# A change to a kernel

A Trainium2 kernel in Tile. Each change is traced through the code before it is run; then its result is given, and at the end why.

## The inputs

From the reference program:

~~~python
D_MODEL = 1024
BATCH = 1
SEQ = 128
DEPTH = 2
DEC_BATCH = 1
DEC_SEQ = 512
PAST_LEN = 128
GRID_W = 64
N_EVEN = (DEPTH + 1) // 2
N_ODD = DEPTH // 2
N_DIR = 2
CONV_W = D_MODEL
CONV_TAPS = 3
WKV_W = D_MODEL
WKV_HEAD_DIM = 64
WKV_HEADS = WKV_W // WKV_HEAD_DIM
DECAY_RANK = 64
ICLR_RANK = 64
GN_EPS = 64e-5
GLA_HEADS = 4
GLA_DK_TOTAL = D_MODEL // 2
GLA_DV_TOTAL = D_MODEL
GLA_DK = GLA_DK_TOTAL // GLA_HEADS
GLA_DV = GLA_DV_TOTAL // GLA_HEADS
GLA_GATE_RANK = 16
GLA_GATE_NORM = 16.0
GLA_CHUNK = 64
EVEN_IN = 4 * CONV_W + 4 * WKV_W
ODD_IN = 2 * GLA_DK_TOTAL + 2 * GLA_DV_TOTAL
EVEN_SPLITS = [CONV_W, 2 * CONV_W, 3 * CONV_W, 4 * CONV_W, 4 * CONV_W + WKV_W, 4 * CONV_W + 2 * WKV_W, 4 * CONV_W + 3 * WKV_W]
ODD_SPLITS = [GLA_DK_TOTAL, 2 * GLA_DK_TOTAL, 2 * GLA_DK_TOTAL + GLA_DV_TOTAL]
NORM_EPS = 1e-6
kernel_name = 'bidir_conv_rwkv7_gla_diffusion_step'
~~~

The reference program's inputs, by name, type and shape:

~~~text
x_prompt: float32 [1, 128, 1024]
x_sample: float32 [1, 512, 1024]
state_wkv: float32 [1, 1, 2, 16, 64, 64]
state_gla: float32 [1, 1, 2, 4, 128, 256]
c: float32 [1, 1024]
c_ctx: float32 [1024]
norm_g: float32 [2, 1024]
ada_w: float32 [2, 1024, 3072]
ada_b: float32 [2, 3072]
final_g: float32 [1024]
e_w_in: float32 [1, 1024, 8192]
e_w_out: float32 [1, 2048, 1024]
conv_w: float32 [1, 3, 1024]
wkv_w0: float32 [1, 2, 1024]
wkv_w1: float32 [1, 2, 1024, 64]
wkv_w2: float32 [1, 2, 64, 1024]
wkv_a0: float32 [1, 2, 1024]
wkv_a1: float32 [1, 2, 1024, 64]
wkv_a2: float32 [1, 2, 64, 1024]
wkv_k_k: float32 [1, 1024]
wkv_k_a: float32 [1, 1024]
wkv_r_k: float32 [1, 16, 64]
wkv_ln_w: float32 [1, 1024]
wkv_ln_b: float32 [1, 1024]
o_w_in: float32 [1, 1024, 3072]
o_w_out: float32 [1, 1024, 1024]
gla_gk1: float32 [1, 2, 1024, 16]
gla_gk2: float32 [1, 2, 16, 512]
gla_gk_b: float32 [1, 2, 512]
gla_g_norm: float32 [1, 256]
~~~

## The kernel

This version passes the check below.

~~~python
import math
from contextlib import ExitStack
import concourse.bass as bass
import concourse.tile as tile
from concourse import mybir
from concourse._compat import with_exitstack
F32 = mybir.dt.float32
F32R = mybir.dt.float32r
AF = mybir.ActivationFunctionType
ALU = mybir.AluOpType
AX = mybir.AxisListType
PSUM = bass.MemoryType.PSUM
P = 128
D = 1024
KT = 8
TOK = 640
HT = 320
NCH = 20
C = 32
CW = math.exp(-0.5)
PCOLS = {}
_off = 0
for _n, _w in (("cc", 16), ("ng", 16), ("adab", 48), ("convw", 24), ("w0", 16), ("a0", 16),
               ("kk", 8), ("ka", 8), ("rk", 8), ("lnw", 8), ("lnb", 8), ("gkb", 8)):
    PCOLS[_n] = _off
    _off += _w
NPC = _off
CCOLS = {}
_off = 0
for _n, _w in (("id", 128), ("E", 32), ("mk", 128), ("sm", 322), ("hs", 2), ("bo", 128)
               ):
    CCOLS[_n] = _off
    _off += _w
NCC = _off
@with_exitstack
def tile_trunk(ctx, tc, A, O):
    nc = tc.nc
    V, S, G, T = nc.vector, nc.scalar, nc.gpsimd, nc.tensor
    def mm(*a, **kw):
        tc.keep_in_program_order(T.matmul(*a, **kw))
    def tr(*a, **kw):
        tc.keep_in_program_order(T.transpose(*a, **kw))
    def prio(x):
        tc.cur_priority = int(x)
    cst = ctx.enter_context(tc.tile_pool(name="cst", bufs=1))
    psM = ctx.enter_context(tc.tile_pool(name="psM", bufs=2, space=PSUM))
    psE = ctx.enter_context(ExitStack())
    psD = psE.enter_context(tc.tile_pool(name="psD", bufs=3, space=PSUM))
    psC = psE.enter_context(tc.tile_pool(name="psC", bufs=1, space=PSUM))
    def pd(name):
        return psD.tile([P, 512], F32, tag="d", name=name)
    def pm(name):
        return psM.tile([P, 512], F32, tag="m", name=name)
    drp = ctx.enter_context(tc.tile_pool(name="drp", bufs=1, space=bass.MemoryType.DRAM))
    oT = drp.tile([2 * D, TOK], F32, name="oT")
    con = cst.tile([P, NCC], F32, name="con")
    nc.sync.dma_start(con, A["consts"])
    prm = cst.tile([P, NPC], F32, name="prm")
    nc.sync.dma_start(prm, A["params"])
    def cc(n, w, o=0):
        return con[:, CCOLS[n] + o:CCOLS[n] + o + w]
    def pc(n, i, w=1):
        return prm[:, PCOLS[n] + i:PCOLS[n] + i + w]
    ident = cc("id", 128)
    der = cst.tile([P, 104], F32, name="der")
    V.tensor_scalar(der[:, 0:32], pc("w0", 0, 32), 0.5, None, op0=ALU.mult)
    V.tensor_scalar(der[:, 32:40], pc("ka", 0, 8), 0.5, None, op0=ALU.mult)
    V.tensor_scalar(der[:, 40:48], pc("ka", 0, 8), -0.5, 1.0, op0=ALU.mult, op1=ALU.add)
    V.tensor_scalar(der[:, 48:72], pc("rk", 0, 24), 0.5, None, op0=ALU.mult)
    V.tensor_scalar(der[:, 72:96], pc("convw", 0, 24), 0.5, None, op0=ALU.mult)
    cf = cst.tile([P, 16], F32, name="cf")
    cth = cst.tile([P, 16], F32, name="cth")
    S.activation(cth, pc("cc", 0, 16), AF.Tanh, scale=0.5)
    V.tensor_scalar(cth, cth, 0.5, 0.5, op0=ALU.mult, op1=ALU.add)
    V.tensor_tensor(cf, cth, pc("cc", 0, 16), op=ALU.mult)
    mhalf = cst.tile([P, 64], F32, name="mhalf")
    G.memset(mhalf, -0.5)
    mod = [cst.tile([P, 24, 2], F32, name=f"mod{l}") for l in range(2)]
    mul = [cst.tile([P, 8, 2], F32, name=f"mul{l}") for l in range(2)]
    e0 = ctx.enter_context(ExitStack())
    wp = e0.enter_context(tc.tile_pool(name="wp", bufs=1))
    hp_ = e0.enter_context(tc.tile_pool(name="hpool", bufs=1))
    def wraw(name):
        return wp.tile([P, 2, P], F32, tag="wraw", bufs=4, name=name)
    def ada(l, n):
        ps = pm(f"pada{l}_{n}")
        for q in range(4):
            w = wraw(f"wada{l}_{n}_{q}")
            nc.sync.dma_start(w, A["ada"][l, n, :, 2 * q:2 * q + 2])
            for k in range(2):
                kk = 2 * q + k
                T.matmul(ps[:, 0:2], w[:, k], cf[:, 2 * kk:2 * kk + 2], start=kk == 0, stop=kk == 7)
        V.tensor_tensor(mod[l][:, n], ps[:, 0:2], pc("adab", l * 24 + n).to_broadcast([P, 2]), op=ALU.add)
        if 8 <= n < 16:
            V.tensor_scalar(mul[l][:, n - 8], mod[l][:, n], 1.0, pc("ng", l * 8 + n - 8), op0=ALU.add, op1=ALU.mult)
    hh = hp_.tile([P, KT, TOK], F32R, name="hh")
    hl = hp_.tile([P, KT, TOK], F32R, name="hl")
    ex = e0.enter_context(ExitStack())
    xp = ex.enter_context(tc.tile_pool(name="xp", bufs=1))
    xt = xp.tile([P, 5, D], F32, name="xt")
    nc.scalar.dma_start(xt[:, 0], A["x_prompt"][0])
    nc.scalar.dma_start(xt[:, 1:5], A["x_sample"][0].rearrange("(t p) d -> p t d", p=P))
    ss = xp.tile([P, 5], F32, name="ss")
    rs = xp.tile([P, 5], F32, name="rs")
    for t in range(5):
        sq = xp.tile([P, D], F32, tag="sq", bufs=2, name=f"sq{t}")
        S.activation(sq, xt[:, t], AF.Square, accum_out=ss[:, t:t + 1])
    V.tensor_scalar(ss, ss, 1.0 / D, 1e-6, op0=ALU.mult, op1=ALU.add)
    G.tensor_tensor(rs, ss, mhalf[:, 0:5], op=ALU.pow)
    for t in range(5):
        V.tensor_scalar(xt[:, t], xt[:, t], rs[:, t:t + 1], None, op0=ALU.mult)
    for n in range(16):
        ada(0, n)
    for k in range(KT):
        pt = pd(f"pxT{k}")
        pt2 = pm(f"pxTp{k}")
        for t in range(5):
            o = pt[:, 128 * (t - 1):128 * t] if t else pt2[:, 0:128]
            T.transpose(o, xt[:, t, k * P:(k + 1) * P], ident)
        hf = xp.tile([P, TOK], F32, tag="hf", bufs=2, name=f"hf{k}")
        for (a, b, j) in ((0, 128, 0), (128, 640, 1)):
            src = pt[:, 0:512] if j else pt2[:, 0:128]
            V.tensor_scalar(hf[:, a:b], src, mul[0][:, k, j:j + 1], mod[0][:, k, j:j + 1], op0=ALU.mult, op1=ALU.add)
        S.activation(hh[:, k], hf, AF.Copy)
        V.tensor_tensor(hl[:, k], hf, hh[:, k].bitcast(F32), op=ALU.subtract)
    ex.close()
    def split_w(pool, w, bufs, name):
        hi = pool.tile(list(w.shape), F32R, tag="whi", bufs=bufs, name="wh_" + name)
        lo = pool.tile(list(w.shape), F32R, tag="wlo", bufs=bufs, name="wl_" + name)
        S.activation(hi, w, AF.Copy)
        G.tensor_tensor(lo, w, hi.bitcast(F32), op=ALU.subtract)
        return lo, hi
    def dense(src, name, evac):
        ws = []
        for q in range(4):
            w = wraw(f"wr_{name}_{q}")
            nc.sync.dma_start(w, src[:, 2 * q:2 * q + 2])
            ws.append(split_w(wp, w, 6, f"{name}_{q}"))
        for s in range(2):
            ps = pd(f"pd_{name}_{s}")
            t = slice(s * HT, (s + 1) * HT)
            for kk in range(KT):
                lo, hi = ws[kk // 2][0][:, kk % 2], ws[kk // 2][1][:, kk % 2]
                mm(ps[:, 0:HT], hi, hh[:, kk, t], start=kk == 0, stop=False)
                yield 134
                mm(ps[:, 0:HT], hi, hl[:, kk, t], start=False, stop=False)
                yield 134
                mm(ps[:, 0:HT], lo, hh[:, kk, t], start=False, stop=kk == KT - 1)
                if kk == KT - 1:
                    evac(ps[:, 0:HT], t)
                yield 134
    def run(g):
        for _ in g:
            pass
    def evac_act(dst, func=AF.Copy, **kw):
        return lambda ps, t: S.activation(dst[:, t], ps, func, **kw)
    def v2(t):
        return t.rearrange("p (s x) -> p s x", s=2)
    L0 = e0
    el = L0.enter_context(tc.tile_pool(name="el", bufs=1))
    wk = L0.enter_context(tc.tile_pool(name="wk", bufs=1))
    def et(tag, name, bufs=1):
        return el.tile([P, TOK], F32, tag=tag, bufs=bufs, name=name)
    hr1 = wk.tile([P, TOK], F32, name="hr1")
    ha1 = wk.tile([P, TOK], F32, name="ha1")
    run(dense(A["w1"], "w1", evac_act(hr1, AF.Tanh)))
    run(dense(A["a1"], "a1", evac_act(ha1)))
    Ai = wk.tile([P, C, C], F32, name="Ai")
    At = wk.tile([P, 240], F32, name="At")
    gst = wk.tile([P, 40], F32, name="gst")
    def lanes_of(s):
        r = [(0, 0, 4 + s), (1, 1, 19 - s)]
        if s < 4:
            r.append((2, 0, s))
        elif s >= 12:
            r.append((2, 1, 15 - s))
        return r
    adaq = [(0, n) for n in range(16, 24)] + [(1, n) for n in range(24)]
    def ada_next():
        ada(*adaq.pop(0))
    def conv_tile(j):
        y0 = et("cy", f"cy{j}")
        cv = et("cv", f"cv{j}")
        def u():
            yield from dense(A["ew"][j], f"u{j}", evac_act(y0))
        def gc():
            yield from dense(A["ew"][16 + j], f"gc{j}", lambda ps, t: V.tensor_tensor(y0[:, t], ps, y0[:, t], op=ALU.mult))
            w = [der[:, 72 + t * 8 + j:72 + t * 8 + j + 1] for t in range(3)]
            G.tensor_scalar(cv, y0, w[1], None, op0=ALU.mult)
            yr = y0.rearrange("p (r x) -> p r x", x=64)
            cr = cv.rearrange("p (r x) -> p r x", x=64)
            V.scalar_tensor_tensor(cr[:, :, 1:], yr[:, :, :-1], w[0], cr[:, :, 1:], op0=ALU.mult, op1=ALU.add)
            V.scalar_tensor_tensor(cr[:, :, :-1], yr[:, :, 1:], w[2], cr[:, :, :-1], op0=ALU.mult, op1=ALU.add)
            V.scalar_tensor_tensor(cv[:, 64:65], y0[:, 63:64], w[0], cv[:, 64:65], op0=ALU.mult, op1=ALU.add)
            V.scalar_tensor_tensor(cv[:, 63:64], y0[:, 64:65], w[2], cv[:, 63:64], op0=ALU.mult, op1=ALU.add)
        def gb():
            yield from dense(A["ew"][8 + j], f"gb{j}", lambda ps, t: V.tensor_tensor(cv[:, t], ps, cv[:, t], op=ALU.mult))
        def zc():
            def zev(ps, t):
                S.activation(y0[:, t], ps, AF.Tanh, scale=0.5)
                V.scalar_tensor_tensor(cv[:, t], y0[:, t], 1.0, cv[:, t], op0=ALU.add, op1=ALU.mult)
                V.tensor_tensor(cv[:, t], ps, cv[:, t], op=ALU.mult)
            yield from dense(A["ew"][24 + j], f"zc{j}", zev)
            G.dma_start(oT[j * P:(j + 1) * P], cv)
        return [u, gc, gb, zc]
    st = {}
    def p_k(hp):
        k = et("k", f"k{hp}")
        st[hp] = dict(k=k)
        yield from dense(A["ew"][40 + hp], f"k{hp}", evac_act(k))
    def p_r(hp):
        r = et("r", f"r{hp}")
        st[hp]["r"] = r
        yield from dense(A["ew"][32 + hp], f"r{hp}", evac_act(r))
    def p_v(hp):
        v = et("v", f"v{hp}", 2)
        st[hp]["v"] = v
        yield from dense(A["ew"][48 + hp], f"v{hp}", evac_act(v))
    def p_lr(hp):
        w2 = wp.tile([P, 2, P], F32, tag="w2", bufs=1, name=f"w2_{hp}")
        nc.sync.dma_start(w2[:, 0], A["w2"][:, hp * P:(hp + 1) * P])
        nc.sync.dma_start(w2[:, 1], A["a2"][:, hp * P:(hp + 1) * P])
        lw, ta = [], []
        for d in range(2):
            for (lst, i, src, boff, tg) in ((lw, 0, hr1, 0, "lw"), (ta, 1, ha1, 16, "ta")):
                o = et(f"{tg}{d}", f"{tg}{hp}_{d}")
                b = der[:, boff + d * 8 + hp:boff + d * 8 + hp + 1]
                for s in range(2):
                    ps = pm(f"plr{hp}_{d}_{tg}_{s}")
                    t = slice(s * HT, (s + 1) * HT)
                    mm(ps[:, 0:HT], w2[64 * d:64 * d + 64, i], src[64 * d:64 * d + 64, t], start=True, stop=True)
                    S.activation(o[:, t], ps[:, 0:HT], AF.Tanh, scale=0.5, bias=b)
                    yield 270
                lst.append(o)
        for d in range(2):
            G.tensor_scalar(lw[d], lw[d], -0.5 * CW, -0.5 * CW, op0=ALU.mult, op1=ALU.add)
            for t in (slice(0, HT), slice(HT, TOK)):
                m, x = cc("sm", HT, d), lw[d][:, t]
                if d == 1:
                    m, x = m[:, ::-1], x[:, ::-1]
                V.tensor_tensor_scan(x, m, x, 0.0, op0=ALU.mult, op1=ALU.add)
        st[hp].update(lw=lw, ta=ta)
    def p_kk(hp):
        k = st[hp]["k"]
        kk = et("kk", f"kk{hp}")
        st[hp]["kk"] = kk
        S.activation(kk, k, AF.Square, scale=pc("kk", hp))
        pss = pm(f"pss{hp}")
        for t in range(5):
            mm(pss[:, 2 * t:2 * t + 2], kk[:, t * P:(t + 1) * P], cc("hs", 2), start=True, stop=True)
        rn = el.tile([P, 10], F32, tag="rn", name=f"rn{hp}")
        V.tensor_scalar(rn, pss[:, 0:10], 1e-24, None, op0=ALU.max)
        G.tensor_tensor(rn, rn, mhalf[:, 0:10], op=ALU.pow)
        rnb = et("gn", f"rnb{hp}")
        V.tensor_copy(rnb.rearrange("p (a x) -> p a x", x=64), rn.unsqueeze(2).to_broadcast([P, 10, 64]))
        st[hp]["rnb"] = rnb
        yield 1000
    def p_kb(hp):
        k, kk, rnb = (st[hp][i] for i in ("k", "kk", "rnb"))
        for (t0, t1) in ((0, 3), (3, 5)):
            prb = pm(f"prb{hp}_{t0}")
            for t in range(t0, t1):
                tr(prb[:, (t - t0) * P:(t - t0 + 1) * P], rnb[:, t * P:(t + 1) * P], ident)
            u = slice(t0 * P, t1 * P)
            V.scalar_tensor_tensor(kk[:, u], k[:, u], pc("kk", hp), prb[:, 0:(t1 - t0) * P], op0=ALU.mult, op1=ALU.mult)
            yield 300
        q = st[hp]
        q["PC"] = wk.tile([P, 16, 3], F32, tag="PC", bufs=2, name=f"PC{hp}")
        q["ar"] = wk.tile([P, 2, NCH, 2, C], F32, tag="ar", bufs=2, name=f"ar{hp}")
        q["bk"] = wk.tile([P, 2, NCH, 2, C], F32, tag="bk", bufs=2, name=f"bk{hp}")
        q["G"] = wk.tile([P, 2, NCH, 2, C], F32, tag="G", bufs=2, name=f"G{hp}")
        q["W"] = wk.tile([P, 16, 3, 64], F32, tag="W", bufs=2, name=f"W{hp}")
    def v3(t, c0, c1):
        return t[:, c0 * C:c1 * C].rearrange("p (c x) -> p c x", x=C)
    def expand(hp, d, c0, c1):
        q = st[hp]
        r, k, kk, lw, ta = q["r"], q["k"], q["kk"], q["lw"][d], q["ta"][d]
        n, nt = c1 - c0, (c1 - c0) * C
        u = slice(c0 * C, c1 * C)
        nm = f"{hp}_{d}_{c0}"
        Pq = el.tile([P, 10 * C], F32, tag="Pq", bufs=1, name="Pq" + nm)
        iP = el.tile([P, 10 * C], F32, tag="iP", bufs=1, name="iP" + nm)
        S.activation(Pq, lw[:, u], AF.Exp)
        S.activation(iP, lw[:, u], AF.Exp, scale=-1.0)
        P3, kk3, r3 = v3(Pq, 0, n), v3(kk, c0, c1), v3(r, c0, c1)
        iP3, ta3, b13 = v3(iP, 0, n), v3(ta, c0, c1), v3(Pq, 0, n)
        PC, ar, bk = q["PC"], q["ar"][:, d, c0:c1], q["bk"][:, d, c0:c1]
        if d == 0:
            V.tensor_tensor(ar[:, :, 0, 1:], kk3[:, :, 1:], P3[:, :, :-1], op=ALU.mult)
            V.tensor_copy(ar[:, :, 0, 0:1], kk3[:, :, 0:1])
            end = P3[:, :, 31]
            if c0 == 0:
                V.tensor_copy(PC[:, 0:4, 2], end[:, 0:4])
                V.tensor_copy(PC[:, 0:6, 0], end[:, 4:10])
            else:
                V.tensor_copy(PC[:, 6:16, 0], end)
        else:
            V.tensor_tensor(ar[:, :, 0, :-1], kk3[:, :, :-1], P3[:, :, 1:], op=ALU.mult)
            V.tensor_copy(ar[:, :, 0, 31:32], kk3[:, :, 31:32])
            end = P3[:, :, 0]
            if c0 == 0:
                V.tensor_copy(PC[:, 12:16, 2], end[:, 0:4][:, ::-1])
                V.tensor_copy(PC[:, 10:16, 1], end[:, 4:10][:, ::-1])
            else:
                V.tensor_copy(PC[:, 0:10, 1], end[:, ::-1])
        V.tensor_tensor(ar[:, :, 1], r3, P3, op=ALU.mult)
        V.scalar_tensor_tensor(Pq, ta[:, u], 1.0, kk[:, u], op0=ALU.add, op1=ALU.mult)
        G.tensor_scalar(ta[:, u], ta[:, u], der[:, 32 + hp:33 + hp], der[:, 40 + hp:41 + hp], op0=ALU.mult, op1=ALU.add)
        V.scalar_tensor_tensor(bk[:, :, 0], b13, 0.5, iP3, op0=ALU.mult, op1=ALU.mult)
        V.tensor_tensor(ta[:, u], ta[:, u], k[:, u], op=ALU.mult)
        V.tensor_tensor(bk[:, :, 1], ta3, iP3, op=ALU.mult)
        for a0 in range(0, n, 5):
            ps = pm(f"pG{nm}_{a0}")
            for i in range(5):
                for h in range(2):
                    R = slice(64 * h, 64 * h + 64)
                    mm(ps[R, 64 * i:64 * i + 64], bk[R, a0 + i].rearrange("p a x -> p (a x)"),
                             ar[R, a0 + i].rearrange("p a x -> p (a x)"), start=True, stop=True)
            dst = q["G"][:, d, c0 + a0:c0 + a0 + 5].rearrange("p c a x -> p c (a x)")
            V.tensor_tensor(dst, ps[:, 0:320].rearrange("p (c x) -> p c x", x=64),
                            cc("mk", 64, 64 * d).unsqueeze(1).to_broadcast([P, 5, 64]), op=ALU.mult)
            yield 520
    def vrows(hp):
        q = st[hp]
        v, W = q["v"], q["W"]
        ps = pm(f"pVs{hp}")
        for t in range(4):
            tr(ps[:, P * t:P * t + P], v[:, (t + 1) * P:(t + 2) * P], ident)
        pv = ps.rearrange("p (t h x) -> p t h x", t=4, h=2)
        pp = pm(f"pVp{hp}")
        for c in range(4):
            tr(pp[0:32, P * c:P * c + P], v[:, c * C:(c + 1) * C], ident)
        pq = pp[0:32].rearrange("p (c h x) -> p c h x", c=4, h=2)
        for h in range(2):
            w = W[64 * h + 32:64 * h + 64]
            for i in range(4):
                S.activation(w[:, i:i + 13:4, 0], pv[32 * i:32 * i + 32, :, h], AF.Copy)
                S.activation(w[:, 3 - i:16 - i:4, 1][:, ::-1], pv[32 * i:32 * i + 32, :, h], AF.Copy)
            S.activation(w[:, 0:4, 2], pq[:, :, h], AF.Copy)
            S.activation(w[:, 12:16, 2][:, ::-1], pq[:, :, h], AF.Copy)
        yield 850
    def bonus(hp):
        q = st[hp]
        ta, r, v = q["ta"], q["r"], q["v"]
        V.tensor_tensor(ta[0], ta[0], ta[1], op=ALU.add)
        V.tensor_tensor(r, ta[0], r, op=ALU.mult)
        rkb = el.tile([P, P], F32, tag="rkb", name=f"rkb{hp}")
        V.tensor_scalar(rkb, cc("bo", 128), der[:, 48 + hp:49 + hp], None, op0=ALU.mult)
        bz = v
        for s in range(2):
            t = slice(s * HT, (s + 1) * HT)
            pb = pm(f"pbn{hp}_{s}")
            mm(pb[:, 0:HT], rkb, r[:, t], start=True, stop=True)
            V.tensor_tensor(bz[:, t], pb[:, 0:HT], v[:, t], op=ALU.mult)
            yield 540
        q["bz"] = bz
    def inv_a(hp):
        Gt = st[hp]["G"]
        gaf = Gt.rearrange("p d c a x -> p (d c a x)")
        for b in range(2):
            ps = pm(f"pA{hp}_{b}")
            for i in range(16):
                t = 16 * b + i
                for d in range(2):
                    for h in range(2):
                        o = t + 512 * d
                        mm(ps[64 * d + 32 * h:64 * d + 32 * h + 32, i * C:(i + 1) * C],
                                 gaf[64 * h:64 * h + 32, o:o + 64 * 31 + 1:64], cc("E", 32)[64 * h:64 * h + 32],
                                 start=True, stop=True)
            pA = ps.rearrange("p (t i) -> p t i", i=C)
            S.activation(Ai[0:64, 16 * b:16 * b + 16], pA[0:64], AF.Copy)
            S.activation(Ai[64:128, :, 16 * b:16 * b + 16], pA[64:128].rearrange("p t i -> p i t"), AF.Copy)
            yield 2100
        for i in range(1, C - 1):
            n = C - 1 - i
            tt = At[:, 0:n * i].rearrange("p (a b) -> p a b", b=i)
            V.tensor_tensor(tt, Ai[:, i + 1:, i:i + 1].to_broadcast([P, n, i]),
                            Ai[:, i:i + 1, 0:i].to_broadcast([P, n, i]), op=ALU.mult)
            V.tensor_tensor(Ai[:, i + 1:, 0:i], Ai[:, i + 1:, 0:i], tt, op=ALU.add)
        af = Ai.rearrange("p a b -> p (a b)")
        V.memset(af[:, 0:C * C:C + 1], 1.0)
    def inv_t(hp):
        Gt = st[hp]["G"]
        af = Ai.rearrange("p a b -> p (a b)")
        ps = pm(f"pTf{hp}")
        for g in range(8):
            tr(ps[:, 64 * g:64 * g + 64], af[0:64, g * 128:(g + 1) * 128], ident[0:64, 0:64])
        pv = ps.rearrange("p (t h c) -> p t h c", t=8, h=2)
        for i in range(4):
            for h in range(2):
                dst = Gt[64 * h:64 * h + 32, 0, :, 0, i::4].rearrange("p c t -> p t c")
                S.activation(dst, pv[32 * i:32 * i + 32, :, h, 0:20], AF.Copy)
        yield 430
        for b in range(4):
            ps = pm(f"pTb{hp}_{b}")
            for i in range(8):
                t = 8 * b + i
                tr(ps[0:32, 64 * i:64 * i + 64], af[64:128, t:t + 32 * 31 + 1:32], ident[64:128, 64:128])
            pv = ps[0:32].rearrange("p (t h c) -> p t h c", t=8, h=2)
            for h in range(2):
                dst = Gt[64 * h:64 * h + 32, 1, :, 0, 8 * b:8 * b + 8].rearrange("p c t -> p t c")
                S.activation(dst, pv[:, :, h, 12:32], AF.Copy)
            yield 430
    def chain_init(hp):
        X = wk.tile([P, 3, 64], F32, tag="X", bufs=2, name=f"X{hp}_i")
        nc.sync.dma_start(X[:, 0:2], A["swkv"][hp])
        G.memset(X[:, 2], 0.0)
        oac = wk.tile([P, NCH, 64], F32, tag="oac", bufs=2, name=f"oac{hp}")
        st[hp]["X"], st[hp]["oac"] = X, oac
    HS = (slice(0, 64), slice(64, 128))
    HU = (slice(0, 32), slice(64, 96))
    HV = (slice(32, 64), slice(96, 128))
    def chain_step(hp, s, gap):
        q = st[hp]
        X, oac, PC, ar, bkc, Gt, W = q["X"], q["oac"], q["PC"], q["ar"], q["bk"], q["G"], q["W"]
        lanes = lanes_of(s)
        nl = len(lanes)
        upd = lanes if s < 15 else lanes[2:]
        l0 = upd[0][0]
        bt = wk.tile([P, 3, 64], F32, tag="bkt", bufs=2, name=f"bkt{hp}_{s}")
        pb = psC.tile([64, 3, 128], F32, tag="pbk", name=f"pbk{hp}_{s}")
        for (l, d, c) in upd:
            tr(pb[:, l], bkc[:, d, c].rearrange("p a x -> p (a x)"), ident)
        for h in range(2):
            S.activation(bt[HS[h], l0:nl], pb[:, l0:nl, 64 * h:64 * h + 64], AF.Copy)
        pa = psC.tile([P, 3, 64], F32, tag="pa", name=f"pa{hp}_{s}")
        pu = psC.tile([P, 2, 3, 64], F32, tag="pu", name=f"pu{hp}_{s}")
        for (l, d, c) in lanes:
            if l == 2 and s in (0, 12):
                continue
            for h in range(2):
                mm(pa[HS[h], l], ar[HS[h], d, c].rearrange("p a x -> p (a x)"), X[HS[h], l], start=l == 0, stop=False)
        for (l, d, c) in lanes:
            for h in range(2):
                mm(pa[HU[h], l], Gt[HV[h], d, c, 0], W[HV[h], s, l], start=False, stop=l == nl - 1)
        gap()
        rh = wk.tile([P, 3, 64], F32, tag="rh", bufs=2, name=f"rh{hp}_{s}")
        S.activation(rh[HU[0], 0:nl], pa[HU[0], 0:nl], AF.Copy)
        V.tensor_copy(rh[HU[1], 0:nl], pa[HU[1], 0:nl])
        for (l, d, c) in lanes:
            for h in range(2):
                mm(pu[HU[h], 0, l], Gt[HU[h], d, c, 0], rh[HU[h], l], start=True, stop=True)
        gap()
        S.activation(W[HU[0], s, 0:nl], pu[HU[0], 0, 0:nl], AF.Copy, scale=-1.0)
        V.tensor_scalar(W[HU[1], s, 0:nl], pu[HU[1], 0, 0:nl], -1.0, None, op0=ALU.mult)
        for (l, d, c) in upd:
            for h in range(2):
                mm(pu[HS[h], 1, l], bt[HS[h], l], W[HS[h], s, l], start=True, stop=True)
        for (l, d, c) in lanes:
            for h in range(2):
                mm(pa[HV[h], l], Gt[HS[h], d, c, 1], W[HS[h], s, l], start=False, stop=l == nl - 1)
        gap()
        Xn = wk.tile([P, 3, 64], F32, tag="X", bufs=2, name=f"X{hp}_{s}")
        V.tensor_tensor(Xn[:, l0:nl], pu[:, 1, l0:nl], X[:, l0:nl], op=ALU.add)
        V.tensor_tensor(Xn[:, l0:nl], Xn[:, l0:nl], PC[:, s, l0:nl].unsqueeze(2).to_broadcast([P, nl - l0, 64]), op=ALU.mult)
        if s == 11:
            G.memset(Xn[:, 2], 0.0)
        q["X"] = Xn
        if s in (3, 15):
            G.dma_start(O["nswkv"][hp, :, s // 8], Xn[:, 2])
        a, b = 4 + s, 19 - s
        if a < b:
            S.activation(oac[:, a:b + 1:b - a], pa[:, 0:2], AF.Copy)
        else:
            V.tensor_tensor(oac[:, b:a + 1:a - b], pa[:, 1::-1], oac[:, b:a + 1:a - b], op=ALU.add)
        if s < 4:
            S.activation(oac[:, s], pa[:, 2], AF.Copy)
        elif s >= 12:
            V.tensor_tensor(oac[:, 15 - s], pa[:, 2], oac[:, 15 - s], op=ALU.add)
    def p_z(hp):
        sz = et("sz", f"sz{hp}")
        def zev(ps, t):
            S.activation(sz[:, t], ps, AF.Tanh, scale=0.5)
            V.scalar_tensor_tensor(sz[:, t], sz[:, t], 1.0, ps, op0=ALU.add, op1=ALU.mult)
        st[hp]["sz"] = sz
        yield from dense(A["ew"][56 + hp], f"zw{hp}", zev)
    def fin_s(hp):
        q = st[hp]
        oac, sz = q["oac"], q["sz"]
        gn = et("gn", f"gn{hp}")
        q["gn"] = gn
        mu, va = gst[:, 0:20], gst[:, 20:40]
        V.tensor_reduce(mu, oac, axis=AX.X, op=ALU.add)
        V.tensor_scalar(mu, mu, 1.0 / 64, None, op0=ALU.mult)
        V.tensor_tensor(oac, oac, mu.unsqueeze(2).to_broadcast([P, NCH, 64]), op=ALU.subtract)
        g6 = gn.rearrange("p (c x) -> p c x", x=64)
        for i in range(2):
            S.activation(g6, oac[:, 10 * i:10 * i + 10], AF.Square)
            V.tensor_reduce(va[:, 10 * i:10 * i + 10], g6, axis=AX.X, op=ALU.add)
        V.tensor_scalar(va, va, 1.0 / 64, 64e-5, op0=ALU.mult, op1=ALU.add)
        G.tensor_tensor(va, va, mhalf[:, 0:20], op=ALU.pow)
        V.tensor_tensor(oac, oac, va.unsqueeze(2).to_broadcast([P, NCH, 64]), op=ALU.mult)
    def fin_t(hp):
        q = st[hp]
        oac, sz, gn = q["oac"], q["sz"], q["gn"]
        g3 = gn.rearrange("p (c x) -> p c x", x=C)
        for c0 in range(0, NCH, 4):
            ps = pm(f"pgn{hp}_{c0}")
            for i in range(4):
                tr(ps[0:64, P * i:P * i + P], oac[:, c0 + i], ident)
            pv = ps[0:64].rearrange("p (c x) -> p c x", x=P)
            for h in range(2):
                S.activation(g3[HS[h], c0:c0 + 4], pv[:, :, 64 * h + 32:64 * h + 64], AF.Identity,
                             scale=der[HS[h], 56 + hp:57 + hp], bias=der[HS[h], 64 + hp:65 + hp])
            yield 430
        V.tensor_tensor(gn, gn, q["bz"], op=ALU.add)
        V.tensor_tensor(gn, gn, sz, op=ALU.mult)
        G.dma_start(oT[D + hp * P:D + (hp + 1) * P], gn)
    NHP = 8
    M = 1000000
    conv = [g for j in range(8) for g in conv_tile(j)]
    CH, EV, SPL, PRE, FIN = 0, 1000, 2000, 3000, 4000
    DC = KT * 6 * 134
    def items_prep_a(n):
        return [(PRE, DC, p_k(n)), (PRE, 2160, p_lr(n))]
    def items_prep_b(n):
        r = [(PRE, 1000, p_kk(n)), (PRE, DC, p_r(n)), (PRE, 600, p_kb(n)), (PRE, DC, p_v(n))]
        r += [(PRE, 1040, expand(n, d, c0, c0 + 10)) for d in range(2) for c0 in (0, 10)]
        r += [(PRE, 850, vrows(n)), (PRE, 1080, bonus(n)), (PRE, 4200, inv_a(n))]
        return r
    def items_prep_c(n):
        return [(PRE, 2150, inv_t(n))]
    def convs(c):
        r = []
        for _ in range(c):
            if conv:
                r.append((FIN, DC, conv.pop(0)()))
        return r
    class Fill:
        def __init__(self, items, gaps):
            self.q, self.gaps = list(items), gaps
            self.per = sum(i[1] for i in items) / gaps
            self.credit = 0
        def __call__(self, all_=False):
            self.credit += self.per
            while self.q and (self.credit > 0 or all_):
                prio(self.q[0][0])
                try:
                    self.credit -= next(self.q[0][2])
                except StopIteration:
                    self.q.pop(0)
            prio(CH)
    Fill(items_prep_a(0) + items_prep_b(0) + convs(6) + items_prep_c(0), 1)(True)
    for hp in range(NHP):
        n = hp + 1
        L = []
        if n < NHP:
            L += items_prep_a(n)
        if hp:
            L.append((FIN, 2150, fin_t(hp - 1)))
        if n < NHP:
            L += items_prep_b(n)
        L.append((FIN, DC, p_z(hp)))
        L += convs(3 if n < NHP else 99)
        if n < NHP:
            L += items_prep_c(n)
        f = Fill(L, 48)
        prio(CH)
        chain_init(hp)
        for s in range(16):
            chain_step(hp, s, f)
        f(True)
        prio(FIN)
        fin_s(hp)
    run(fin_t(NHP - 1))
    while adaq:
        ada_next()
    prio(40 * M)
    L0.close()
    def gate_rows(l, gp):
        t = gp.tile([P, 2, D], F32, name=f"gate{l}")
        for j in range(2):
            for half in range(2):
                ps = pm(f"pgate{l}_{j}_{half}")
                for i in range(4):
                    k = 4 * half + i
                    dg = gp.tile([P, P], F32, tag="dg", bufs=2, name=f"dg{l}_{j}_{k}")
                    G.tensor_scalar(dg, ident, mod[l][:, 16 + k, j:j + 1], None, op0=ALU.mult)
                    T.matmul(ps[:, P * i:P * i + P], ones, dg, start=True, stop=True)
                S.activation(t[:, j, 512 * half:512 * half + 512], ps, AF.Copy)
        return t
    def tdense(src, kt, lhs, wpool, accs, name, evac):
        ps = [accs(f"ps_{name}_{t}") for t in range(5)]
        for k in range(kt):
            w = wpool.tile([P, 512], F32, tag="wraw", bufs=3, name=f"wr_{name}_{k}")
            nc.sync.dma_start(w, src[:, k])
            lo, hi = split_w(wpool, w, 3, f"{name}_{k}")
            for t in range(5):
                lh, ll = lhs(k, t)
                T.matmul(ps[t], lh, hi, start=k == 0, stop=False)
                T.matmul(ps[t], ll, hi, start=False, stop=False)
                T.matmul(ps[t], lh, lo, start=False, stop=k == kt - 1)
        for t in range(5):
            evac(t, ps[t])
    psE.close()
    e1 = ctx.enter_context(ExitStack())
    ones = cst.tile([P, P], F32, name="ones")
    G.memset(ones, 1.0)
    x1d = drp.tile([5, P, D], F32, name="x1d")
    psA = e1.enter_context(tc.tile_pool(name="psA", bufs=5, space=PSUM))
    def acc(name):
        return psA.tile([P, 512], F32, tag="acc", name=name)
    w1p = e1.enter_context(tc.tile_pool(name="w1p", bufs=1))
    h1p = e1.enter_context(tc.tile_pool(name="h1p", bufs=1))
    x1p = e1.enter_context(tc.tile_pool(name="x1p", bufs=1))
    g1p = e1.enter_context(tc.tile_pool(name="g1p", bufs=1))
    x1 = x1p.tile([P, 5, D], F32, name="x1")
    eo = e1.enter_context(ExitStack())
    op = eo.enter_context(tc.tile_pool(name="op", bufs=1))
    gt0 = gate_rows(0, op)
    osp = []
    for k in range(16):
        ot = op.tile([P, TOK], F32, tag="ot", bufs=3, name=f"ot{k}")
        nc.sync.dma_start(ot, oT[k * P:(k + 1) * P])
        oh = op.tile([P, TOK], F32R, name=f"oh{k}")
        ol = op.tile([P, TOK], F32R, name=f"ol{k}")
        S.activation(oh, ot, AF.Copy)
        V.tensor_tensor(ol, ot, oh.bitcast(F32), op=ALU.subtract)
        osp.append((oh, ol))
    nc.scalar.dma_start(x1[:, 0], A["x_prompt"][0])
    nc.scalar.dma_start(x1[:, 1:5], A["x_sample"][0].rearrange("(t p) d -> p t d", p=P))
    def resid(gt, n):
        def f(t, ps):
            y = g1p.tile([P, 512], F32, tag="y", bufs=2, name=f"y{n}_{t}_{gt.name}")
            u = slice(512 * n, 512 * n + 512)
            V.tensor_tensor(y, ps, gt[:, min(t, 1), u], op=ALU.mult)
            V.tensor_tensor(x1[:, t, u], x1[:, t, u], y, op=ALU.add)
        return f
    for n in range(2):
        tdense(A["eo"][n], 16, lambda k, t: (osp[k][0][:, t * P:t * P + P], osp[k][1][:, t * P:t * P + P]),
               w1p, acc, f"eo{n}", resid(gt0, n))
    eo.close()
    def rstd(src, n, name, width, eps, pool):
        s1 = pool.tile([P, n], F32, tag="ss" + name, bufs=1, name="ss" + name)
        r1 = pool.tile([P, n], F32, tag="rs" + name, bufs=1, name="rs" + name)
        for i in range(n):
            sq = pool.tile([P, width], F32, tag="sqs", bufs=1, name=f"sq{name}{i}")
            S.activation(sq, src(i), AF.Square, accum_out=s1[:, i:i + 1])
        V.tensor_scalar(s1, s1, 1.0 / width, eps, op0=ALU.mult, op1=ALU.add)
        G.tensor_tensor(r1, s1, mhalf[:, 0:n], op=ALU.pow)
        return r1
    hh1 = h1p.tile([P, KT, TOK], F32R, tag="hh", name="hh1")
    hl1 = h1p.tile([P, KT, TOK], F32R, tag="hl", name="hl1")
    en = e1.enter_context(ExitStack())
    np_ = en.enter_context(tc.tile_pool(name="np_", bufs=1))
    r1 = rstd(lambda t: x1[:, t], 5, "n1", D, 1e-6, np_)
    xs = []
    for t in range(5):
        x = np_.tile([P, D], F32, name=f"xs{t}")
        V.tensor_scalar(x, x1[:, t], r1[:, t:t + 1], None, op0=ALU.mult)
        G.dma_start(x1d[t], x1[:, t])
        xs.append(x)
    for k in range(KT):
        pt = acc(f"p1T{k}")
        pt2 = pm(f"p1Tp{k}")
        for t in range(5):
            o = pt[:, 128 * (t - 1):128 * t] if t else pt2[:, 0:128]
            T.transpose(o, xs[t][:, k * P:(k + 1) * P], ident)
        hf = np_.tile([P, TOK], F32, tag="hf", bufs=2, name=f"h1f{k}")
        for (a, b, j) in ((0, 128, 0), (128, 640, 1)):
            src = pt if j else pt2[:, 0:128]
            V.tensor_scalar(hf[:, a:b], src, mul[1][:, k, j:j + 1], mod[1][:, k, j:j + 1], op0=ALU.mult, op1=ALU.add)
        S.activation(hh1[:, k], hf, AF.Copy)
        V.tensor_tensor(hl1[:, k], hf, hh1[:, k].bitcast(F32), op=ALU.subtract)
    en.close()
    el1 = e1.enter_context(ExitStack())
    lp = el1.enter_context(tc.tile_pool(name="lp", bufs=1))
    con1 = lp.tile([P, 898], F32, name="con1")
    nc.sync.dma_start(con1, A["consts1"])
    def dense1(src, name, m, evac):
        ws = []
        for q in range(2):
            w = w1p.tile([P, 4, m], F32, tag="wraw", bufs=3, name=f"wr_{name}_{q}")
            nc.sync.dma_start(w, src[:, 4 * q:4 * q + 4])
            ws.append(split_w(w1p, w, 3, f"{name}_{q}"))
        for s in range(2):
            ps = acc(f"pd_{name}_{s}")
            t = slice(s * HT, (s + 1) * HT)
            for kk in range(KT):
                lo, hi = ws[kk // 4][0][:, kk % 4], ws[kk // 4][1][:, kk % 4]
                T.matmul(ps[0:m, 0:HT], hi, hh1[:, kk, t], start=kk == 0, stop=False)
                T.matmul(ps[0:m, 0:HT], hi, hl1[:, kk, t], start=False, stop=False)
                T.matmul(ps[0:m, 0:HT], lo, hh1[:, kk, t], start=False, stop=kk == KT - 1)
            evac(ps[0:m, 0:HT], t)
    hg = lp.tile([48, TOK], F32, name="hg")
    dense1(A["gk1"], "gk1", 48, lambda ps, t: S.activation(hg[:, t], ps, AF.Copy))
    gk2 = lp.tile([48, 512], F32, name="gk2")
    nc.sync.dma_start(gk2[0:16], A["gk2"][0])
    nc.sync.dma_start(gk2[32:48], A["gk2"][1])
    lg = {}
    for h in range(4):
        for d in range(2):
            t_ = lp.tile([P, TOK], F32, name=f"lg{h}_{d}")
            bcol = pc("gkb", 4 * d + h)
            for s in range(2):
                t = slice(s * HT, (s + 1) * HT)
                ps = acc(f"pgk{h}_{d}_{s}")
                T.matmul(ps[:, 0:HT], gk2[32 * d:32 * d + 16, h * P:h * P + P], hg[32 * d:32 * d + 16, t], start=True, stop=True)
                ea = lp.tile([P, HT], F32, tag="ea", bufs=2, name=f"ea{h}_{d}_{s}")
                S.activation(ea, ps[:, 0:HT], AF.Abs, bias=bcol)
                S.activation(ea, ea, AF.Exp, scale=-1.0)
                S.activation(ea, ea, AF.Ln, bias=1.0)
                V.tensor_scalar(t_[:, t], ps[:, 0:HT], bcol, 0.0, op0=ALU.add, op1=ALU.min)
                V.tensor_tensor(t_[:, t], t_[:, t], ea, op=ALU.subtract)
            x = t_ if d == 0 else t_[:, ::-1]
            V.tensor_tensor_scan(x, con1[:, 0:TOK] if d == 0 else con1[:, 1:TOK + 1][:, ::-1], x, 0.0, op0=ALU.mult, op1=ALU.add)
            lg[h, d] = t_
    vt = lp.tile([P, 5, D], F32, name="vt")
    lhs1 = lambda k, t: (hh1[:, k, t * P:t * P + P], hl1[:, k, t * P:t * P + P])
    for n in range(2):
        tdense(A["ov"][n], 8, lhs1, w1p, acc, f"ov{n}",
               lambda t, ps: S.activation(vt[:, t, 512 * n:512 * n + 512], ps, AF.Copy))
    gnb = lp.tile([P, 256], F32, name="gnb")
    nc.sync.dma_start(gnb, A["gnorm"].partition_broadcast(P))
    G.tensor_scalar(gnb, gnb, 0.5, None, op0=ALU.mult)
    og = x1
    for n in range(2):
        def zev(t, ps):
            o = og[:, t, 512 * n:512 * n + 512]
            S.activation(o, ps, AF.Tanh, scale=0.5)
            V.scalar_tensor_tensor(o, o, 1.0, ps, op0=ALU.add, op1=ALU.mult)
            o3 = o.rearrange("p (h x) -> p h x", h=2)
            V.tensor_tensor(o3, o3, gnb.unsqueeze(1).to_broadcast([P, 2, 256]), op=ALU.mult)
        tdense(A["ov"][2 + n], 8, lhs1, w1p, acc, f"oz{n}", zev)
    ISC = 1.0 / 16.0
    for h in range(4):
        qk = []
        for i in range(2):
            t_ = lp.tile([P, TOK], F32, tag=f"qk{i}", bufs=1, name=f"qk{h}_{i}")
            dense1(A["oqk"][4 * i + h], f"qk{h}_{i}", P,
                   lambda ps, t: S.activation(t_[:, t], ps, AF.Copy, scale=(128.0 ** -0.5) if i == 0 else 1.0))
            qk.append(t_)
        em, el_, qe, ke, Sm = {}, {}, {}, {}, {}
        for d in range(2):
            b3 = lg[h, d].rearrange("p (c x) -> p c x", x=P)
            last = b3[:, :, 127 if d == 0 else 0]
            midc = b3[:, :, 63 if d == 0 else 64]
            mb = lp.tile([P, 3, 5], F32, tag=f"mb{d}", bufs=2, name=f"mb{h}_{d}")
            V.tensor_copy(mb[:, 0], midc)
            V.tensor_tensor(mb[:, 1], last, midc, op=ALU.subtract)
            V.tensor_tensor(b3, b3, mb[:, 0].unsqueeze(2).to_broadcast([P, 5, P]), op=ALU.subtract)
            S.activation(mb[:, 0:2], mb[:, 0:2], AF.Exp, scale=ISC)
            em[d], el_[d] = mb[:, 0], mb[:, 1]
            qe[d] = lp.tile([P, TOK], F32, tag=f"qe{d}", bufs=1, name=f"qe{h}_{d}")
            ke[d] = lp.tile([P, TOK], F32, tag=f"ke{d}", bufs=1, name=f"ke{h}_{d}")
            S.activation(qe[d], lg[h, d], AF.Exp, scale=ISC)
            S.activation(ke[d], lg[h, d], AF.Exp, scale=-ISC)
            V.tensor_tensor(qe[d], qe[d], qk[0], op=ALU.mult)
            V.tensor_tensor(ke[d], ke[d], qk[1], op=ALU.mult)
            for seq in range(2):
                order = ([0] if seq == 0 else [1, 2, 3, 4])[::1 if d == 0 else -1]
                if seq == 1:
                    st0 = lp.tile([P, 256], F32, tag=f"st0{d}", bufs=1, name=f"st0{h}_{d}")
                    nc.sync.dma_start(st0, A["sgla"][d, h])
                    cur = st0
                for ci, c in enumerate(order):
                    lastc = ci == len(order) - 1
                    if seq == 1:
                        sm = lp.tile([P, 256], F32, tag=f"sm{d}_{c}", bufs=1, name=f"sm{h}_{d}_{c}")
                        V.tensor_scalar(sm, cur, em[d][:, c:c + 1], None, op0=ALU.mult)
                        Sm[d, c] = sm
                        if lastc:
                            continue
                    pk = pm(f"pk{h}_{d}_{c}")
                    T.transpose(pk[:, 0:P], ke[d][:, c * P:c * P + P], ident)
                    kt = lp.tile([P, P], F32, tag="kt", bufs=2, name=f"kt{h}_{d}_{c}")
                    S.activation(kt, pk[:, 0:P], AF.Copy)
                    pS = pm(f"pS{h}_{d}_{c}")
                    T.matmul(pS[:, 0:256], kt, vt[:, c, 256 * h:256 * h + 256], start=True, stop=True)
                    nx = lp.tile([P, 256], F32, tag="nx", bufs=2, name=f"nx{h}_{d}_{c}")
                    if seq == 0:
                        V.tensor_scalar(nx, pS[:, 0:256], el_[d][:, c:c + 1], None, op0=ALU.mult)
                        G.dma_start(O["nsgla"][d, h], nx)
                    else:
                        V.tensor_tensor(nx, pS[:, 0:256], sm, op=ALU.add)
                        V.tensor_scalar(nx, nx, el_[d][:, c:c + 1], None, op0=ALU.mult)
                        cur = nx
        sso = lp.tile([P, 5], F32, tag="sso", bufs=2, name=f"sso{h}")
        rso = lp.tile([P, 5], F32, tag="rso", bufs=2, name=f"rso{h}")
        for c in range(5):
            u = slice(c * P, c * P + P)
            pA = pm(f"patt{h}_{c}")
            for d in range(2):
                T.matmul(pA[:, P * d:P * d + P], ke[d][:, u], qe[d][:, u], start=True, stop=True)
            at = lp.tile([P, 2, P], F32, tag="at", bufs=2, name=f"at{h}_{c}")
            V.memset(at, 0.0)
            for d in range(2):
                V.copy_predicated(at[:, d], con1[:, 642 + P * d:642 + P * d + P].bitcast(mybir.dt.uint32), pA[:, P * d:P * d + P])
            V.tensor_tensor(at[:, 0], at[:, 0], at[:, 1], op=ALU.add)
            po = acc(f"po{h}_{c}")[:, 0:256]
            T.matmul(po, at[:, 0], vt[:, c, 256 * h:256 * h + 256], start=True, stop=c == 0)
            if c > 0:
                for d in range(2):
                    T.matmul(po, qe[d][:, u], Sm[d, c], start=False, stop=d == 1)
            sq = lp.tile([P, 256], F32, tag="osq", bufs=1, name=f"osq{h}_{c}")
            S.activation(sq, po, AF.Square, accum_out=sso[:, c:c + 1])
            V.tensor_scalar(rso[:, c:c + 1], sso[:, c:c + 1], 1.0 / 256, 1e-6, op0=ALU.mult, op1=ALU.add)
            G.tensor_tensor(rso[:, c:c + 1], rso[:, c:c + 1], mhalf[:, 0:1], op=ALU.pow)
            o = og[:, c, 256 * h:256 * h + 256]
            V.scalar_tensor_tensor(o, po, rso[:, c:c + 1], o, op0=ALU.mult, op1=ALU.mult)
    el1.close()
    f1p = e1.enter_context(tc.tile_pool(name="f1p", bufs=1))
    gt1 = gate_rows(1, f1p)
    fgb = f1p.tile([P, D], F32, name="fgb")
    nc.sync.dma_start(fgb, A["final_g"].partition_broadcast(P))
    oh1 = h1p.tile([P, KT, TOK], F32R, tag="hh", name="oh1")
    ol1 = h1p.tile([P, KT, TOK], F32R, tag="hl", name="ol1")
    for k in range(KT):
        pt = acc(f"poT{k}")
        pt2 = pm(f"poTp{k}")
        for (src, t0, n, ps) in ((og, 1, 4, pt), (og, 0, 1, pt2)):
            for i in range(n):
                T.transpose(ps[:, P * i:P * i + P], og[:, t0 + i, k * P:k * P + P], ident)
            u = slice(t0 * P, (t0 + n) * P)
            S.activation(oh1[:, k, u], ps[:, 0:n * P], AF.Copy)
            V.tensor_tensor(ol1[:, k, u], ps[:, 0:n * P], oh1[:, k, u].bitcast(F32), op=ALU.subtract)
    for t in range(5):
        nc.sync.dma_start(x1[:, t], x1d[t])
    for n in range(2):
        tdense(A["oo"][n], 8, lambda k, t: (oh1[:, k, t * P:t * P + P], ol1[:, k, t * P:t * P + P]),
               w1p, acc, f"oo{n}", resid(gt1, n))
    r2 = rstd(lambda t: x1[:, t], 5, "fin", D, 1e-6, f1p)
    for t in range(5):
        y = f1p.tile([P, D], F32, tag="yo", bufs=2, name=f"yo{t}")
        V.scalar_tensor_tensor(y, x1[:, t], r2[:, t:t + 1], fgb, op0=ALU.mult, op1=ALU.mult)
        nc.sync.dma_start(O["yp"] if t == 0 else O["ys"][(t - 1) * P:t * P], y)
def pack(inputs):
    import numpy as np
    f = np.float32
    g = {k: np.asarray(v) for k, v in inputs.items()}
    A = {}
    A["x_prompt"] = np.ascontiguousarray(g["x_prompt"])
    A["x_sample"] = np.ascontiguousarray(g["x_sample"])
    col = lambda a: np.asarray(a).reshape(-1, P).T
    cc = np.stack([g["c_ctx"].reshape(8, P), g["c"].reshape(8, P)], 1).reshape(16, P).T
    parts = [cc, col(g["norm_g"]), col(g["ada_b"]), col(g["conv_w"][0]), col(g["wkv_w0"][0]), col(g["wkv_a0"][0]),
             col(g["wkv_k_k"][0]), col(g["wkv_k_a"][0]), col(g["wkv_r_k"][0]), col(g["wkv_ln_w"][0]),
             col(g["wkv_ln_b"][0]), col(g["gla_gk_b"][0])]
    A["params"] = np.ascontiguousarray(np.concatenate(parts, 1))
    assert A["params"].shape == (P, NPC)
    con = np.zeros((P, NCC), f)
    def put(n, a):
        con[:, CCOLS[n]:CCOLS[n] + a.shape[1]] = a
    put("id", np.eye(P, dtype=f))
    p = np.arange(P)
    i = p % 32
    E = np.zeros((P, 32), f)
    E[p, i] = -1.0
    put("E", E)
    t = np.arange(32)
    for d in range(2):
        lt = (i[:, None] < t[None]) if d == 0 else (i[:, None] > t[None])
        eq = i[:, None] == t[None]
        con[:, CCOLS["mk"] + 64 * d:CCOLS["mk"] + 64 * d + 64] = np.concatenate([lt, lt | eq], 1).astype(f)
    sm = np.ones((P, 322), f)
    sm[:, 0::32] = 0.0
    put("sm", sm)
    sg = np.ones((P, 642), f)
    sg[:, 0::128] = 0.0
    j, tt = np.arange(P)[:, None], np.arange(P)[None]
    A["consts1"] = np.concatenate([sg, (j <= tt).astype(f), (j >= tt).astype(f)], 1)
    hs = np.zeros((P, 2), f)
    hs[:64, 0] = 1
    hs[64:, 1] = 1
    put("hs", hs)
    put("bo", np.kron(np.eye(2, dtype=f), np.ones((64, 64), f)))
    A["consts"] = con
    def blocks(w, n):
        k = w.shape[0] // P
        return np.ascontiguousarray(w.reshape(k, P, w.shape[1] // n, n).transpose(2, 1, 0, 3))
    A["ada"] = np.stack([blocks(g["ada_w"][l], P) for l in range(2)])
    A["ew"] = blocks(g["e_w_in"][0], P)
    for n in ("w1", "a1"):
        A[n] = np.ascontiguousarray(g["wkv_" + n][0].reshape(2, 8, P, 64).transpose(2, 1, 0, 3).reshape(P, 8, 128))
    for n in ("w2", "a2"):
        A[n] = np.ascontiguousarray(g["wkv_" + n][0].reshape(128, D))
    ow = g["o_w_in"][0]
    A["oqk"] = blocks(ow[:, :1024], P)
    A["ov"] = blocks(ow[:, 1024:], 512)
    A["eo"] = blocks(g["e_w_out"][0], 512)
    A["oo"] = blocks(g["o_w_out"][0], 512)
    gk1 = np.zeros((8, P, 48), f)
    gk1[:, :, 0:16] = g["gla_gk1"][0, 0].reshape(8, P, 16)
    gk1[:, :, 32:48] = g["gla_gk1"][0, 1].reshape(8, P, 16)
    A["gk1"] = np.ascontiguousarray(gk1.transpose(1, 0, 2))
    A["gk2"] = np.ascontiguousarray(g["gla_gk2"][0])
    A["gnorm"] = np.ascontiguousarray(g["gla_g_norm"][0])
    A["final_g"] = np.ascontiguousarray(g["final_g"])
    A["sgla"] = np.ascontiguousarray(g["state_gla"][0, 0])
    sw = g["state_wkv"][0, 0]
    A["swkv"] = np.ascontiguousarray(sw.reshape(2, 8, 2, 64, 64).transpose(1, 2, 4, 0, 3).reshape(8, P, 2, 64))
    return A
_OUTS = (("yp", (P, D)), ("ys", (4 * P, D)), ("nswkv", (8, P, 2, 64)), ("nsgla", (2, 4, P, 256)))
def kernel(**inputs):
    import numpy as np
    import concourse.bacc as bacc
    from concourse.bass_utils import run_bass_kernel_spmd
    nc = bacc.Bacc("TRN2", target_bir_lowering=False, num_devices=1)
    arrays, A, O = {}, {}, {}
    for name, a in pack(inputs).items():
        arrays[f"in_{name}_dram"] = a
        A[name] = nc.dram_tensor(f"in_{name}_dram", a.shape, mybir.dt.from_np(a.dtype), kind="ExternalInput").ap()
    for i, (name, shape) in enumerate(_OUTS):
        O[name] = nc.dram_tensor(f"out_{i}_dram", shape, F32, kind="ExternalOutput").ap()
    with tile.TileContext(nc) as tc:
        tile_trunk(tc, A, O)
    r = run_bass_kernel_spmd(nc, [arrays], core_ids=[0]).results[0]
    yp, ys, sw, sg = (np.asarray(r[f"out_{i}_dram"]) for i in range(4))
    sw = sw.reshape(8, 2, 64, 2, 64).transpose(3, 0, 1, 4, 2).reshape(1, 1, 2, 16, 64, 64)
    return (yp.reshape(1, P, D), ys.reshape(1, 4 * P, D), np.ascontiguousarray(sw), sg.reshape(1, 1, 2, 4, P, 256))
~~~

## The check

Each version is built for the chip and then run in the instruction-level simulator with its race detector on. The run must end, and the outputs must be finite and agree with the reference within bounds. A version can fail by a data race, a semaphore race, a deadlock, NaN or inf, wrong values, a read of memory that it has not written, or a refusal by the build. The simulator fills memory that was never written with NaN and refuses most reads of bytes that still belong to an earlier tile. Tile gives a tile its slot at its first write; tiles of one tag take their slots in the order in which the code first writes them, while other ready work may be reordered; a deadlock over slots is found when the kernel is built.

## Change 1, to the kernel above

~~~diff
--- before.py
+++ after.py
@@ -40,6 +40,7 @@
         tc.keep_in_program_order(T.matmul(*a, **kw))
     def tr(*a, **kw):
         tc.keep_in_program_order(T.transpose(*a, **kw))
+    CH, EV, SPL, PRE, FIN = 0, 1000, 2000, 3000, 4000
     def prio(x):
         tc.cur_priority = int(x)
     cst = ctx.enter_context(tc.tile_pool(name="cst", bufs=1))
@@ -132,10 +133,13 @@
         return lo, hi
     def dense(src, name, evac):
         ws = []
+        pr = tc.cur_priority
+        prio(SPL)
         for q in range(4):
             w = wraw(f"wr_{name}_{q}")
             nc.sync.dma_start(w, src[:, 2 * q:2 * q + 2])
             ws.append(split_w(wp, w, 6, f"{name}_{q}"))
+        prio(pr)
         for s in range(2):
             ps = pd(f"pd_{name}_{s}")
             t = slice(s * HT, (s + 1) * HT)
@@ -147,7 +151,9 @@
                 yield 134
                 mm(ps[:, 0:HT], lo, hh[:, kk, t], start=False, stop=kk == KT - 1)
                 if kk == KT - 1:
+                    prio(EV)
                     evac(ps[:, 0:HT], t)
+                    prio(pr)
                 yield 134
     def run(g):
         for _ in g:
@@ -509,23 +515,26 @@
     NHP = 8
     M = 1000000
     conv = [g for j in range(8) for g in conv_tile(j)]
-    CH, EV, SPL, PRE, FIN = 0, 1000, 2000, 3000, 4000
     DC = KT * 6 * 134
-    def items_prep_a(n):
-        return [(PRE, DC, p_k(n)), (PRE, 2160, p_lr(n))]
-    def items_prep_b(n):
-        r = [(PRE, 1000, p_kk(n)), (PRE, DC, p_r(n)), (PRE, 600, p_kb(n)), (PRE, DC, p_v(n))]
-        r += [(PRE, 1040, expand(n, d, c0, c0 + 10)) for d in range(2) for c0 in (0, 10)]
-        r += [(PRE, 850, vrows(n)), (PRE, 1080, bonus(n)), (PRE, 4200, inv_a(n))]
-        return r
-    def items_prep_c(n):
-        return [(PRE, 2150, inv_t(n))]
+    def it_head(n):
+        if n >= NHP:
+            return [], [], []
+        return [(PRE, DC, p_k(n))], [(PRE, 2160, p_lr(n))], [(PRE, 1000, p_kk(n))]
+    def it_exp(n, d):
+        return [(PRE, 1040, expand(n, d, c0, c0 + 10)) for c0 in (0, 10)]
     def convs(c):
         r = []
         for _ in range(c):
             if conv:
                 r.append((FIN, DC, conv.pop(0)()))
         return r
+    def it_body(n, z):
+        if n >= NHP:
+            return z + convs(99)
+        k1, lr1, kk1 = it_head(n + 1)
+        b1, b2 = [(PRE, DC, p_r(n)), (PRE, 600, p_kb(n))], [(PRE, DC, p_v(n))]
+        return (b1, b2 + it_exp(n, 0) + convs(1) + it_exp(n, 1) + z + [(PRE, 850, vrows(n)), (PRE, 4200, inv_a(n))] + k1
+                + [(PRE, 1080, bonus(n))] + lr1 + convs(1) + kk1 + convs(2 if n == 0 else 1) + [(PRE, 2150, inv_t(n))])
     class Fill:
         def __init__(self, items, gaps):
             self.q, self.gaps = list(items), gaps
@@ -540,20 +549,17 @@
                 except StopIteration:
                     self.q.pop(0)
             prio(CH)
-    Fill(items_prep_a(0) + items_prep_b(0) + convs(6) + items_prep_c(0), 1)(True)
+    a, b = it_body(0, convs(2))
+    Fill(sum(it_head(0), []) + a + b, 1)(True)
     for hp in range(NHP):
         n = hp + 1
-        L = []
+        z = [(FIN, DC, p_z(hp))]
+        L = [(FIN, 2150, fin_t(hp - 1))] if hp else []
         if n < NHP:
-            L += items_prep_a(n)
-        if hp:
-            L.append((FIN, 2150, fin_t(hp - 1)))
-        if n < NHP:
-            L += items_prep_b(n)
-        L.append((FIN, DC, p_z(hp)))
-        L += convs(3 if n < NHP else 99)
-        if n < NHP:
-            L += items_prep_c(n)
+            a, b = it_body(n, z)
+            L = a + L + b
+        else:
+            L += it_body(n, z)
         f = Fill(L, 48)
         prio(CH)
         chain_init(hp)
~~~

### Trace

1. The diff, in order.
 - The constants `CH, EV, SPL, PRE, FIN` move to the top of the function with the same values.
 - `dense` saves `pr = tc.cur_priority`, sets `SPL` around the loads and splits (tags wraw, whi, wlo), and sets `EV` around `evac`.
 - `items_prep_*` become `it_head`, `it_exp` and `it_body`. Items for n+1 (k, lr, kk) move into the body of n, touching tags k, lw, ta, kk, gn and rn.
 - The prologue becomes `a, b = it_body(0, convs(2))`.
 - The loop puts `a` (p_r, p_kb) before `fin_t(hp - 1)`, then `b`. `p_z` moves forward inside `b`.

2. Do the priorities change a result? `prio(pr)` restores the value captured when the generator starts, and Fill has already called `prio(self.q[0][0])` by then. Matmuls still go through `keep_in_program_order`. Tile derives the waits from each tile's accesses, so priority alters only the choice among ready instructions. The names are bound before `dense` runs. Closed.

3. Can the splits starve for slots? Each dense takes four of the six whi and wlo slots. Its matmuls release them in order, and wraw has four slots freed by the split. No later dense's split can take a slot first, because one tag is first written in code order. Closed.

4. Tag k, one slot. `p_k(n+1)` writes after `inv_a(n)` in the list. The readers of k(n) are `p_kk(n)`, `p_kb(n)` and both `it_exp(n, d)`, all earlier. `st[n+1]` is created by p_k before p_lr and p_kk use it. The same check for lw and ta: `lr1` follows `bonus(n)`, whose `V.tensor_tensor(ta[0], ta[0], ta[1], ...)` and following multiply are the last readers of ta(n). kk(n) is last read in `it_exp(n, 1)`, before `kk1`. These close.

5. Tags r and v. r(n+1) is written in `a` of iteration hp = n, while `bonus(n)` ran in iteration n-1. v has two slots: v(hp+1) takes the slot of v(hp-1), whose last reader is `fin_t(hp-1)` through `q["bz"]`. The list is `a + L + b`, with `p_v` in `b` after fin_t. sz(hp) also comes after `fin_t(hp-1)` in `b`. Closed.

6. Tag gn, one slot, is shared by rnb and gn. Does it deadlock? Take hp = 2. rnb2 is written by kk1 inside body(1), during iteration 0. `fin_s(0)` then asks for gn0 and must await the release of rnb2, which `p_kb(2)` reads only in iteration 1's `a`. That reader comes later in the code than fin_s(0). Does p_kb(2) depend on fin_s(0)? It needs k, kk, rnb, a psM slot and the PE order behind chain 1's steps. Chain 1 uses oac1, the other of two slots, and its own X. Nothing there needs gn0, and fin_s owns no PSUM tile. The scheduler can therefore run p_kb(2) first. fin_t(0), which needs gn0, is listed after `a`. At the tail, it_head(8) is empty, so fin_s(6) and fin_s(7) have no rnb in front. No cycle.

7. PC, ar, bk, G and W have two slots, and p_kb(hp+1) reuses those of hp-1, whose chain came in the preceding iteration. Ai is written by inv_a(n) and read by inv_t(n); nothing of n+1 uses it in between. Closed.

8. The conv items, run by hand. `conv` is u0, gc0, gb0, zc0, u1, gc1, .... Python evaluates the argument first in `it_body(0, convs(2))`, so z = [u0, gc0]. Inside it_body the return expression is `b2 + it_exp(n, 0) + convs(1) + it_exp(n, 1) + z + ...`. That `convs(1)` now pops gb0, and its place is before z. The next convs(1) gives zc0 and convs(2) gives u1, gc1. Fill's order is therefore p_v, exp d0, **gb0**, exp d1, **u0, gc0**, ..., zc0, ..., u1, gc1.

9. Does the order of gb0 and gc0 matter? A generator's body runs when Fill calls `next`, so emission follows the list. gb0's evacuation is `V.tensor_tensor(cv[:, t], ps, cv[:, t], op=ALU.mult)`: it reads cv0 as an input. The only earlier writer of cv in conv_tile is gc, beginning with `G.tensor_scalar(cv, y0, w[1], ...)`, now later. Tile gives the slot at this very instruction, whose input is those bytes. For t = 0:320 and 320:640 alike, the read finds bytes cv0 has never written. Pool el opens after `ex.close()`, so the slot may lie on bytes of the xp tiles or on untouched memory. Both are invalid reads.

10. The consequence if the run went on: gc0 overwrites all 640 columns of cv0, so the gb factor is lost, zc0 finishes, and oT rows 0 to 127 are wrong. This follows the bad read on every schedule, because gb0's access to cv0 precedes gc0's write in traced order.

11. Other trips. For hp = 0 to 6, z is p_z and holds no conv, and the three convs pops are one each, in list order. Iteration 0 gives gb1, zc1, u2. The middle trip, hp = 3, gives u4, gc4, gb4. The count is 6 + 21 = 27 of 32, and the last body, `z + convs(99)`, takes five. Only the prologue is inverted.

12. Weighing. The slot rotations close, with gn the closest one, closed by p_kb standing in `a` before fin_t. The prologue's inversion is certain and is met at the evacuation of gb0: a read of cv0 before any write. Wrong values or NaN would only follow from it. The forecast is a refused read of memory that was never written or belongs to an earlier tile.

Verdict before the run: it reads memory that it has not written, or goes out of bounds (chance of passing: 3 in 100).

### Result

The version read memory that it had not written, or went out of bounds.

~~~text
RuntimeError: Attempt to read data for sbuf tensor cv0_681 (id: 128) accessed memory that's potentially conflicting with
  - xt_102 (line 101, id: 18)
~~~

## Trying a fix

Steps 8 and 9 found it: the prologue's `convs(2)` takes u0 and gc0 first, so the inner `convs(1)` places gb0 ahead of gc0. The message's `cv0_681` (id 128) is the cv0 that gb0's evacuation reads unwritten; `xt_102` (line 101, id 18) is the earlier xp tile.

~~~diff
--- before.py
+++ after.py
@@ -534,5 +534,5 @@
         k1, lr1, kk1 = it_head(n + 1)
         b1, b2 = [(PRE, DC, p_r(n)), (PRE, 600, p_kb(n))], [(PRE, DC, p_v(n))]
-        return (b1, b2 + it_exp(n, 0) + convs(1) + it_exp(n, 1) + z + [(PRE, 850, vrows(n)), (PRE, 4200, inv_a(n))] + k1
+        return (b1, b2 + it_exp(n, 0) + convs(1) + it_exp(n, 1) + (z or convs(2)) + [(PRE, 850, vrows(n)), (PRE, 4200, inv_a(n))] + k1
                 + [(PRE, 1080, bonus(n))] + lr1 + convs(1) + kk1 + convs(2 if n == 0 else 1) + [(PRE, 2150, inv_t(n))])
     class Fill:
@@ -550,5 +550,5 @@
                     self.q.pop(0)
             prio(CH)
-    a, b = it_body(0, convs(2))
+    a, b = it_body(0, [])
     Fill(sum(it_head(0), []) + a + b, 1)(True)
     for hp in range(NHP):
~~~

The prologue now pops u0, then gc0 and gb0, then zc0, then u1 and gc1, each where it is listed, so cv0 is written before gb0 reads it. It still takes six items; later bodies pass a nonempty z and keep their order. No tile or space is added. The remaining risk is a fault hidden so far. Chance of passing: 87 in 100.

The patched version passed the check.

The run confirms the cure: every cv tile is written before it is read, and no deadlock over the gn slot was found; the patched version was not run on a chip. The second hunk takes away the early pops, which restores the order; the first keeps the prologue at six conv items. Little is given up: u0 moves ahead of `it_exp(0, 1)`, and an empty z now means two more conv items. Popping each item only when Fill reaches it would also do.

## Why change 1 failed

The rule comes from the code: `conv` items must run in the order u, gc, gb, zc, because u writes the y0 that gc reads, gc's `G.tensor_scalar(cv, y0, w[1], ...)` gives cv its first value, gb multiplies into it, and zc finishes cv and stores it. `convs` pops when the list is built, while Fill runs by position. In the earlier kernel each list had one `convs` call, so pop order was run order.

A chip would be harmed (not run): gc0 later overwrites all of cv0, so the gb factor is lost and oT rows 0 to 127 are wrong.

The trace in hindsight. The cause was reached by steps 8 and 9. One false detail stands in step 11: "The middle trip, hp = 3, gives u4, gc4, gb4." The prologue pops six and hp = 0, 1, 2 pop nine, so hp = 3 starts at item 15 counted from 0 and gives zc3, u4, gc4. The totals 27 of 32 and five left recount correctly.

Step 9 left open whether the slot lay on xp bytes or untouched memory; the message settles it as xt. The runs also bear out step 6: a deadlock over slots is found when the kernel is built, and the failing version was built and stopped at a read in the simulator. The patched version keeps the order around gn and passed the check.

To carry over. When a change splits one call that pops from a shared list into several calls placed in an expression, write out both the evaluation order, arguments first, and the run order, and check that every producer still runs before its reader.
